# Removal of unused semaphores and of a dead parameter across the raw-engine trunk kernel (RWKV/S5 layer plus MLA layer)

A Trainium2 kernel in raw Bass, reviewed for correctness before it was run.

## The reference

~~~python
import math
import jax, jax.numpy as jnp
from jax import lax
import numpy as np
D_MODEL = 2048
BATCH = 1
SEQ = 512
DEPTH = 2
N_EVEN = (DEPTH + 1) // 2
N_ODD = DEPTH // 2
RWKV_WIDTH = D_MODEL // 2
RWKV_HEAD = 64
RWKV_HEADS = RWKV_WIDTH // RWKV_HEAD
RWKV_LORA = 64
S5_WIDTH = D_MODEL // 2
S5_GROUP = 16
S5_GROUPS = S5_WIDTH // S5_GROUP
S5_STATE = 64
A_IN = 4 * RWKV_WIDTH + 2 * RWKV_LORA
B_IN = 2 * S5_WIDTH
EVEN_IN = A_IN + B_IN
EVEN_MIX = RWKV_WIDTH + S5_WIDTH
MLA_HEADS = 16
QK_NOPE = 128
QK_ROPE = 64
V_HEAD = 128
Q_LORA = 512
KV_LORA = 512
MLA_WIDTH = MLA_HEADS * V_HEAD
ODD_IN = Q_LORA + KV_LORA + QK_ROPE + MLA_WIDTH
ROPE_BASE = 10000.0
Q_BLOCK = 128
NORM_EPS = 1e-6
LNX_EPS = 64e-5
kernel_name = 'hybrid_rwkv7_s5_mla_trunk'
def rms_norm(x, g):
    xf = x.astype(jnp.float32)
    xf = xf * lax.rsqrt(jnp.mean(xf * xf, axis=-1, keepdims=True) + NORM_EPS)
    return xf * g.astype(jnp.float32)
def ada_modulation(c, w, b):
    m = (jax.nn.silu(c.astype(jnp.float32)) @ w + b)[:, None, :]
    return m[..., :D_MODEL], m[..., D_MODEL:2 * D_MODEL], m[..., 2 * D_MODEL:]
def token_shift(p, mu):
    prev = jnp.pad(p, ((0, 0), (1, 0), (0, 0)))[:, :-1]
    return p + (prev - p) * mu
def rwkv7_time_mix(p, mu, w0, w2, a0, a2, k_k, k_a, r_k, lnx_g, lnx_b):
    bsz, seq, _ = p.shape
    W, H, N, R = RWKV_WIDTH, RWKV_HEADS, RWKV_HEAD, RWKV_LORA
    p = token_shift(p.astype(jnp.float32), mu)
    r, k, v, g = p[..., :W], p[..., W:2 * W], p[..., 2 * W:3 * W], p[..., 3 * W:4 * W]
    w_lo, a_lo = p[..., 4 * W:4 * W + R], p[..., 4 * W + R:]
    w = -jax.nn.softplus(-(w0 + jnp.tanh(w_lo) @ w2)) - 0.5
    decay = jnp.exp(-jnp.exp(w))
    a = jax.nn.sigmoid(a0 + a_lo @ a2)
    heads = lambda t: t.reshape(bsz, seq, H, N)
    kk = heads(k * k_k)
    kk = kk * lax.rsqrt(jnp.maximum(jnp.sum(kk * kk, -1, keepdims=True), 1e-24))
    k = k * (1.0 + (a - 1.0) * k_a)
    r, k, v, decay, a = heads(r), heads(k), heads(v), heads(decay), heads(a)
    def step(state, inp):
        r_t, dec_t, k_t, v_t, rem_t, rep_t = inp
        sa = jnp.einsum('bhvk,bhk->bhv', state, rem_t)
        state = (state * dec_t[:, :, None, :] + sa[..., None] * rep_t[:, :, None, :]
                 + v_t[..., None] * k_t[:, :, None, :])
        return state, jnp.einsum('bhvk,bhk->bhv', state, r_t)
    tm = lambda t: jnp.swapaxes(t, 0, 1)
    xs = (tm(r), tm(decay), tm(k), tm(v), tm(-kk), tm(kk * a))
    s0 = jnp.zeros((bsz, H, N, N), jnp.float32)
    _, y = lax.scan(step, s0, xs)
    y = tm(y)
    mean = jnp.mean(y, -1, keepdims=True)
    var = jnp.mean(jnp.square(y - mean), -1, keepdims=True)
    y = ((y - mean) * lax.rsqrt(var + LNX_EPS)).reshape(bsz, seq, W) * lnx_g + lnx_b
    bonus = jnp.sum(r * k * r_k.reshape(H, N), -1, keepdims=True) * v
    y = y + bonus.reshape(bsz, seq, W)
    return y * jax.nn.silu(g)
def complex_linear_combine(left, right):
    a1r, a1i, b1r, b1i = left
    a2r, a2i, b2r, b2i = right
    return (a2r * a1r - a2i * a1i, a2r * a1i + a2i * a1r,
            a2r * b1r - a2i * b1i + b2r, a2r * b1i + a2i * b1r + b2i)
def s5_ssm(u, lam_re, lam_im, log_dt, b_re, b_im, c_re, c_im, d, glu_w, glu_b):
    bsz, seq, _ = u.shape
    G, P, N = S5_GROUPS, S5_GROUP, S5_STATE
    u = u.astype(jnp.float32)
    ug = u.reshape(bsz, seq, G, P)
    lam_re = lam_re.astype(jnp.float32)
    lam_im = lam_im.astype(jnp.float32)
    dt = jnp.exp(log_dt.astype(jnp.float32))[:, None]
    mag = jnp.exp(lam_re * dt)
    e_re, e_im = mag * jnp.cos(lam_im * dt), mag * jnp.sin(lam_im * dt)
    den = lam_re * lam_re + lam_im * lam_im
    coef_re = ((e_re - 1.0) * lam_re + e_im * lam_im) / den
    coef_im = (e_im * lam_re - (e_re - 1.0) * lam_im) / den
    bb_re = coef_re[..., None] * b_re - coef_im[..., None] * b_im
    bb_im = coef_re[..., None] * b_im + coef_im[..., None] * b_re
    bu_re = jnp.einsum('blgp,gnp->blgn', ug, bb_re)
    bu_im = jnp.einsum('blgp,gnp->blgn', ug, bb_im)
    a_re = jnp.broadcast_to(e_re, (1, seq, G, N))
    a_im = jnp.broadcast_to(e_im, (1, seq, G, N))
    _, _, x_re, x_im = lax.associative_scan(complex_linear_combine, (a_re, a_im, bu_re, bu_im), axis=1)
    y = jnp.einsum('gpn,blgn->blgp', c_re, x_re) - jnp.einsum('gpn,blgn->blgp', c_im, x_im)
    y = y.reshape(bsz, seq, S5_WIDTH) + d * u
    y = jax.nn.gelu(y)
    return y * jax.nn.sigmoid(y @ glu_w + glu_b)
def rope_tables(positions):
    inv_freq = 1.0 / (ROPE_BASE ** (jnp.arange(0, QK_ROPE, 2, dtype=jnp.float32) / QK_ROPE))
    ang = positions.astype(jnp.float32)[..., None] * inv_freq
    return jnp.cos(ang), jnp.sin(ang)
def apply_rope(t, cos, sin):
    half = t.shape[-1] // 2
    t1, t2 = t[..., :half], t[..., half:]
    return jnp.concatenate([t1 * cos - t2 * sin, t2 * cos + t1 * sin], axis=-1)
def mla_attention(p, cos, sin, q_norm, w_q_up, kv_norm, w_kv_up):
    bsz, seq, _ = p.shape
    H = MLA_HEADS
    p = p.astype(jnp.float32)
    o1, o2, o3 = Q_LORA, Q_LORA + KV_LORA, Q_LORA + KV_LORA + QK_ROPE
    c_q, c_kv, k_pe, g = p[..., :o1], p[..., o1:o2], p[..., o2:o3], p[..., o3:]
    q = (rms_norm(c_q, q_norm) @ w_q_up).reshape(bsz, seq, H, QK_NOPE + QK_ROPE)
    kv = (rms_norm(c_kv, kv_norm) @ w_kv_up).reshape(bsz, seq, H, QK_NOPE + V_HEAD)
    q_nope = q[..., :QK_NOPE]
    q_pe = apply_rope(q[..., QK_NOPE:], cos[:, :, None], sin[:, :, None])
    k_nope, v = kv[..., :QK_NOPE], kv[..., QK_NOPE:]
    k_pe = apply_rope(k_pe, cos, sin)
    n_blk = seq // Q_BLOCK
    blocks = lambda t: jnp.moveaxis(t.reshape(bsz, n_blk, Q_BLOCK, H, t.shape[-1]), 1, 0)
    k_idx = jnp.arange(seq)
    scale = 1.0 / math.sqrt(QK_NOPE + QK_ROPE)
    def attend(inp):
        qn, qp, blk = inp
        s = (jnp.einsum('bqhd,bkhd->bhqk', qn, k_nope)
             + jnp.einsum('bqhd,bkd->bhqk', qp, k_pe)).astype(jnp.float32)
        q_idx = blk * Q_BLOCK + jnp.arange(Q_BLOCK)
        causal = q_idx[:, None] >= k_idx[None, :]
        s = jnp.where(causal, s * scale, -1e30)
        probs = jax.nn.softmax(s, axis=-1)
        return jnp.einsum('bhqk,bkhd->bqhd', probs, v)
    o = lax.map(attend, (blocks(q_nope), blocks(q_pe), jnp.arange(n_blk)))
    o = jnp.moveaxis(o, 0, 1).reshape(bsz, seq, H * V_HEAD)
    return o * jax.nn.silu(g)
def setup_inputs(seed: int = 0) -> dict:
    key = jax.random.key(seed)
    keys = jax.random.split(key, 64)
    counter = [0]
    def nk():
        counter[0] += 1
        return keys[counter[0] - 1]
    def nrm(shape, scale):
        return scale * jax.random.normal(nk(), shape, jnp.float32)
    def gain(shape):
        return 1.0 + nrm(shape, 0.05)
    def unif(shape, lo, hi):
        return jax.random.uniform(nk(), shape, jnp.float32, lo, hi)
    D, NE, NO = D_MODEL, N_EVEN, N_ODD
    x = nrm((BATCH, SEQ, D), 1.0)
    c = nrm((BATCH, D), 1.0)
    positions = (jax.random.randint(nk(), (BATCH, 1), 0, 1024, jnp.int32)
                 + jnp.arange(SEQ, dtype=jnp.int32)[None, :])
    s5_n = jnp.pi * jnp.arange(S5_STATE, dtype=jnp.float32)
    return {
        'x': x, 'c': c, 'positions': positions,
        'ev_ada_w': nrm((NE, D, 3 * D), 0.5 * D ** -0.5),
        'ev_ada_b': nrm((NE, 3 * D), 0.01),
        'ev_norm_pre': gain((NE, D)),
        'ev_norm_post': gain((NE, D)),
        'ev_w_in': nrm((NE, D, EVEN_IN), D ** -0.5),
        'ev_mu': unif((NE, A_IN), 0.0, 1.0),
        'ev_w0': unif((NE, RWKV_WIDTH), -6.0, -1.0),
        'ev_w2': nrm((NE, RWKV_LORA, RWKV_WIDTH), 0.5 * RWKV_LORA ** -0.5),
        'ev_a0': nrm((NE, RWKV_WIDTH), 0.1),
        'ev_a2': nrm((NE, RWKV_LORA, RWKV_WIDTH), 0.5 * RWKV_LORA ** -0.5),
        'ev_k_k': 0.85 + nrm((NE, RWKV_WIDTH), 0.05),
        'ev_k_a': gain((NE, RWKV_WIDTH)),
        'ev_r_k': nrm((NE, RWKV_WIDTH), 0.1),
        'ev_lnx_g': gain((NE, RWKV_WIDTH)),
        'ev_lnx_b': nrm((NE, RWKV_WIDTH), 0.01),
        'ev_lam_re': -0.5 + nrm((NE, S5_GROUPS, S5_STATE), 0.01),
        'ev_lam_im': s5_n + nrm((NE, S5_GROUPS, S5_STATE), 0.01),
        'ev_log_dt': unif((NE, S5_GROUPS), math.log(1e-3), math.log(1e-1)),
        'ev_b_re': nrm((NE, S5_GROUPS, S5_STATE, S5_GROUP), (2.0 * S5_GROUP) ** -0.5),
        'ev_b_im': nrm((NE, S5_GROUPS, S5_STATE, S5_GROUP), (2.0 * S5_GROUP) ** -0.5),
        'ev_c_re': nrm((NE, S5_GROUPS, S5_GROUP, S5_STATE), (2.0 * S5_STATE) ** -0.5),
        'ev_c_im': nrm((NE, S5_GROUPS, S5_GROUP, S5_STATE), (2.0 * S5_STATE) ** -0.5),
        'ev_d': nrm((NE, S5_WIDTH), 1.0),
        'ev_glu_w': nrm((NE, S5_WIDTH, S5_WIDTH), S5_WIDTH ** -0.5),
        'ev_glu_b': nrm((NE, S5_WIDTH), 0.01),
        'ev_w_out': nrm((NE, EVEN_MIX, D), EVEN_MIX ** -0.5),
        'od_ada_w': nrm((NO, D, 3 * D), 0.5 * D ** -0.5),
        'od_ada_b': nrm((NO, 3 * D), 0.01),
        'od_norm_pre': gain((NO, D)),
        'od_norm_post': gain((NO, D)),
        'od_w_in': nrm((NO, D, ODD_IN), D ** -0.5),
        'od_q_norm': gain((NO, Q_LORA)),
        'od_w_q_up': nrm((NO, Q_LORA, MLA_HEADS * (QK_NOPE + QK_ROPE)), Q_LORA ** -0.5),
        'od_kv_norm': gain((NO, KV_LORA)),
        'od_w_kv_up': nrm((NO, KV_LORA, MLA_HEADS * (QK_NOPE + V_HEAD)), KV_LORA ** -0.5),
        'od_w_out': nrm((NO, MLA_WIDTH, D), MLA_WIDTH ** -0.5),
    }
def reference(x, c, positions, ev_ada_w, ev_ada_b, ev_norm_pre, ev_norm_post, ev_w_in, ev_mu,
              ev_w0, ev_w2, ev_a0, ev_a2, ev_k_k, ev_k_a, ev_r_k, ev_lnx_g, ev_lnx_b,
              ev_lam_re, ev_lam_im, ev_log_dt, ev_b_re, ev_b_im, ev_c_re, ev_c_im, ev_d,
              ev_glu_w, ev_glu_b, ev_w_out, od_ada_w, od_ada_b, od_norm_pre, od_norm_post,
              od_w_in, od_q_norm, od_w_q_up, od_kv_norm, od_w_kv_up, od_w_out):
    h = x.astype(jnp.float32)
    cos, sin = rope_tables(positions)
    for i in range(DEPTH):
        j = i // 2
        if i % 2 == 0:
            shift, scale, gate = ada_modulation(c, ev_ada_w[j], ev_ada_b[j])
            z = rms_norm(h, ev_norm_pre[j]) * (1.0 + scale) + shift
            p = z @ ev_w_in[j]
            y_a = rwkv7_time_mix(p[..., :A_IN], ev_mu[j], ev_w0[j], ev_w2[j], ev_a0[j], ev_a2[j],
                                 ev_k_k[j], ev_k_a[j], ev_r_k[j], ev_lnx_g[j], ev_lnx_b[j])
            y_b = s5_ssm(p[..., A_IN:A_IN + S5_WIDTH], ev_lam_re[j], ev_lam_im[j], ev_log_dt[j],
                         ev_b_re[j], ev_b_im[j], ev_c_re[j], ev_c_im[j], ev_d[j],
                         ev_glu_w[j], ev_glu_b[j])
            y_b = y_b * jax.nn.silu(p[..., A_IN + S5_WIDTH:].astype(jnp.float32))
            y = jnp.concatenate([y_a, y_b], axis=-1) @ ev_w_out[j]
            post = ev_norm_post[j]
        else:
            shift, scale, gate = ada_modulation(c, od_ada_w[j], od_ada_b[j])
            z = rms_norm(h, od_norm_pre[j]) * (1.0 + scale) + shift
            p = z @ od_w_in[j]
            y = mla_attention(p, cos, sin, od_q_norm[j], od_w_q_up[j], od_kv_norm[j],
                              od_w_kv_up[j]) @ od_w_out[j]
            post = od_norm_post[j]
        h = h + gate * rms_norm(y, post)
    return h.astype(x.dtype)
_drawn_inputs = setup_inputs
def setup_inputs(seed=0):
    import zlib
    import numpy as np
    out = dict(_drawn_inputs(seed))
    spreads = {}
    factors = {'ev_ada_b': 4.292,
     'ev_norm_post': 3.676,
     'ev_w2': 4.727,
     'ev_a0': 5.068,
     'ev_lnx_g': 4.437,
     'ev_lnx_b': 8.0,
     'ev_lam_re': 64.0,
     'ev_lam_im': 50.72,
     'ev_log_dt': 60.384,
     'ev_b_re': 64.0,
     'ev_b_im': 64.0,
     'ev_c_re': 64.0,
     'ev_c_im': 64.0,
     'ev_glu_b': 41.262,
     'od_ada_b': 4.437,
     'od_norm_pre': 3.44,
     'od_norm_post': 3.769,
     'od_q_norm': 8.0,
     'od_kv_norm': 3.721}
    for name, (base, spread) in spreads.items():
        noise = np.random.default_rng([zlib.crc32(name.encode()), seed]).standard_normal(out[name].shape)
        drawn = base * np.exp(spread * noise) if base else spread * noise
        out[name] = __import__('jax').numpy.asarray(drawn.astype(out[name].dtype))
    for name, factor in factors.items():
        out[name] = (out[name] * factor).astype(out[name].dtype)
    return out
~~~

## The kernel before

This version passed the check below.

Parts that the change does not touch are left out, as marked.

~~~python
import concourse.bass as bass
from concourse import mybir
from contextlib import ExitStack
import numpy as np
F32 = mybir.dt.float32
F32R = mybir.dt.float32r
ALU = mybir.AluOpType
ACT = mybir.ActivationFunctionType
AX = mybir.AxisListType
P = 128
D = 2048
L = 512
KT = D // P
TT = L // P
W = D // 2
FT = W // P
HN = 64
CH = 64
NC = L // CH
LEVELS = 6
DECAY = float(np.exp(-0.5))
G, GP, NS = 64, 16, 64
T8 = P // GP
C8 = L // T8
GB = P // GP
NP = 2 * T8 + 1
MAGIC = 12582912.0
TURN = 6.283185307179586
TURN_A = 6.28125
TURN_B = TURN - TURN_A
SAFE_TURN = 6.283185
EPS = 1e-6
LNX_EPS = 64e-5
H = 16
SCALE = 192 ** -0.5
PIECE = 2048
QUARTER = 3 * D // 4
P_IN0 = 0
P_GLU = P_IN0 + 1 + 24 * 2
P_OUT0 = P_GLU + 4
P_IN1 = P_OUT0 + 16
P_UP = P_IN1 + 1 + 12 * 2
P_OUT1 = P_UP + 16
N_PIECES = P_OUT1 + 16
VECTORS = (("c", 16), ("mu", 33), ("pre0", 16), ("ab0", 32), ("w0", 8), ("a0", 8),
           ("kk", 8), ("ka", 8), ("rk", 8), ("lnxg", 8), ("lnxb", 8), ("glub", 8),
           ("pre1", 16), ("ab1", 32), ("qn", 4), ("kvn", 4))
COLS, NCOLS = {}, 0
# ... lines 49 to 67 left out
class Banks:
    def __init__(self, banks):
        self.banks, self.jobs = banks, []
    def add(self, key, reader):
        self.jobs.append((key, reader))
# ... lines 73 to 81 left out
    def bank(self, key):
        return self.banks[(self.number(key) - 1) % len(self.banks)]
    def before(self, key):
        n = self.number(key) - 1 - len(self.banks)
        return self.jobs[n][0] if n >= 0 else None
def rwkv_jobs():
    jobs = Banks(range(6))
# ... lines 89 to 138 left out
def trunk(nc, A, out):
    ctx = ExitStack()
    with ctx:
        slab_bytes = (nc.sbuf_usable_end - nc.sbuf_base - 1024) // 32 * 32
        slab = nc.alloc_sbuf_tensor("slab", [P, slab_bytes // 4], F32)
# ... lines 144 to 153 left out
        def sem(name):
            return ctx.enter_context(nc.semaphore(name))
        def dram(name, shape):
            return nc.dram_tensor(name, shape, F32).ap()
# ... lines 158 to 171 left out
        small = sb("small", [P, 16])
        gp = [sb("gp0", [P, D]), None]
        keep = top[0]
        xt = sb("xt", [P, TT, D])
# ... lines 176 to 178 left out
        gp[1] = sb("gp1", [P, D])
        lo_in = sb("lo_in", [P, L])
        shift = sb("shift", [P, 2, L + 1])
        res = [sb(f"res{s}", [P, 2, L]) for s in range(2)]
# ... lines 183 to 246 left out
        gsig = [sb(f"gsig{s}", [P, 2, L]) for s in range(2)]
        sgt = [sb(f"sgt{s}", [P, 2, L]) for s in range(2)]
        assert top[0] <= keep + 80 * 1024
        top[0] = keep2
        x6 = sb("x6", [P, TT, D])
        y6 = sb("y6", [P, TT, D])
        ztmp6 = sb("ztmp6", [P, 2, L])
        assert top[0] <= keep + 80 * 1024
        top[0] = keep2
        sg1 = sb("sg1", [P, H, L])
        key_pe = sb("key_pe", [P, L])
        rot = sb("rot", [P, L])
        rope_c = sb("rope_c", [P, 2])
        fold = sb("fold", [P, P])
        here = top[0]
        cq = sb("cq", [P, 8, L])
        ktmp = sb("ktmp", [P, L])
        pos = sb("pos", [P, L], mybir.dt.int32)
        r1, r2, rms_kv = sb("r1", [P, L]), sb("r2", [P, L]), sb("rms_kv", [P, L])
        assert top[0] <= keep + 80 * 1024
        top[0] = here
        probs = [sb(f"probs{a}", [P, TT, L]) for a in range(2)]
        qn, qp, key9 = ([sb(f"{n}{a}", [P, L]) for a in range(2)] for n in ("qn", "qp", "key"))
        v9 = sb("v9", [P, TT, 2 * P])
        assert top[0] <= keep + 80 * 1024
        top[0] = keep + 144 * 1024
        pt9 = [sb(f"pt9{n}", [P, L]) for n in range(2)]
        neg_tri = sb("neg_tri", [P, P])
        stat = sb("stat", [P, 3, 8])
        aj = attention_jobs()
        ps = [ctx.enter_context(nc.psum_tensor(f"ps{i}", [P, 512], F32)) for i in range(8)]
        def col(name, i, n=1):
            o = COLS[name][0]
            return cols[:, o + i:o + i + n]
        def rcol(name, i, j=0, step=1, rows=slice(0, P)):
            o, n = COLS[name]
            return cols[rows, o:o + n // step * step].rearrange("p (a b) -> p a b", b=step)[:, i, j:j + 1]
        raw_full = [sem(f"raw_full{s}") for s in range(2)]
        hi_ready, lo_ready, piece_used = sem("hi_ready"), sem("lo_ready"), sem("piece_used")
        phase_over = sem("phase_over")
        dve_chain, act_chain = sem("dve_chain"), sem("act_chain")
        cols_in, ident_in, x_in, gb_in = sem("cols_in"), sem("ident_in"), sem("x_in"), sem("gb_in")
        consts_set, csilu_set = sem("consts_set"), sem("csilu_set")
        ada_full = [sem(f"ada_full{s}") for s in range(2)]
        ada_used = sem("ada_used")
        acc_ready, mod_sums, mod_ready = sem("acc_ready"), sem("mod_sums"), sem("mod_ready")
        x_normed, x_turned, z_scaled = sem("x_normed"), sem("x_turned"), sem("z_scaled")
        z_ready, zbank_free = sem("z_ready"), sem("zbank_free")
        sq_done, root_done = sem("sq_done"), sem("root_done")
        proj_out = sem("proj_out")
        mixed = sem("mixed")
        tanh_done = sem("tanh_done")
        res_stored = [sem(f"res_stored{s}") for s in range(2)]
        u_stored = [sem(f"u_stored{s}") for s in range(2)]
        mask_in = sem("mask_in")
        pair_in = [sem(f"pair_in{u}") for u in range(2)]
        r_job, r_dve, r_act = sem("r_job"), sem("r_dve"), sem("r_act")
        key_squared, cum_done, exp_done, norm_max = (sem(n) for n in (
            "key_squared", "cum_done", "exp_done", "norm_max"))
        norm_root, bonus_in, operands, v_blocks, state_zero = (sem(n) for n in (
            "norm_root", "bonus_in", "operands", "v_blocks", "state_zero"))
        y_out, y_centred, y_squared, y_root = (sem(n) for n in (
            "y_out", "y_centred", "y_squared", "y_root"))
        y_ready, y_copied = sem("y_ready"), sem("y_copied")
        mix_stored = sem("mix_stored")
        s5_in, ucm_in, kpad_ready, u_grouped = sem("s5_in"), sem("ucm_in"), sem("kpad_ready"), sem("u_grouped")
        s_job, s_dve, s_act = sem("s_job"), sem("s_dve"), sem("s_act")
        s5_angle, s5_sine, s5_mag = sem("s5_angle"), sem("s5_sine"), sem("s5_mag")
        w_ready, x_ready, w3_in = sem("w_ready"), sem("x_ready"), sem("w3_in")
        gy_stored, gy_in, sgt_in = sem("gy_stored"), sem("gy_in"), [sem(f"sgt_in{s}") for s in range(2)]
        gy_split, glu_out, glu_mixed = sem("gy_split"), sem("glu_out"), sem("glu_mixed")
        glu_stored = [sem(f"glu_stored{s}") for s in range(2)]
        mix_in, mix_split, out_read, h_in = (sem(n) for n in ("mix_in", "mix_split", "out_read", "h_in"))
        y_finished, h_ready, h_stored = sem("y_finished"), sem("h_ready"), sem("h_stored")
        rope_in, angle, rope_sine, rot_ready = (sem(n) for n in (
            "rope_in", "angle", "rope_sine", "rot_ready"))
        in1_read, key_rotated, key_folded, key_ready = (sem(n) for n in (
            "in1_read", "key_rotated", "key_folded", "key_ready"))
        c_squared, c_summed, c_root, c_split = (sem(n) for n in (
            "c_squared", "c_summed", "c_root", "c_split"))
        a_job, a_act, a_dve = sem("a_job"), sem("a_act"), sem("a_dve")
        max_ready, probs_ready, o_ready, o_read = (sem(n) for n in (
            "max_ready", "probs_ready", "o_ready", "o_read"))
        attended = sem("attended")
        block = ctx.enter_context(nc.Block())
        def load_piece(sp, k, n):
            s = n % 2
            if isinstance(k, int) and k == 0 and n < 2:
                pass
            else:
                sp.wait_ge(hi_ready, k * 2 + (n - 1))
                sp.wait_ge(lo_ready, k * 2 + (n - 1))
            sp.dma_start(raw[s][:, :], A["ws"][k + n // 2, s]).then_inc(raw_full[s], 16)
        def split_hi(act, k, n):
            s = n % 2
            act.wait_ge(raw_full[s], k * 16 + (n // 2 + 1) * 16)
            if not (isinstance(k, int) and k == 0 and n < 2):
                act.wait_ge(piece_used, k * 2 + (n - 1))
            act.activation(whi[s][:, :], raw[s][:, :], ACT.Copy).then_inc(hi_ready, 1)
        def split_lo(pool, k, n):
            s = n % 2
            pool.wait_ge(hi_ready, k * 2 + (n + 1))
            pool.tensor_tensor(wlo[s][:, :], raw[s][:, :], whi[s][:, :].bitcast(F32),
                               ALU.subtract).then_inc(lo_ready, 1)
        def piece_ready(pe, k, n):
            pe.wait_ge(hi_ready, k * 2 + (n + 1))
            pe.wait_ge(lo_ready, k * 2 + (n + 1))
        def over(eng, n):
            eng.drain().then_inc(phase_over, 1)
            eng.wait_ge(phase_over, 3 * n)
        def load_ada(sp, layer, k, q):
            s = q % 2
            if not (isinstance(k, int) and k == 0 and q < 2 and layer == 0):
                sp.wait_ge(ada_used, k * 4 + (64 * layer + q - 1))
            sp.dma_start(ada[s][:, :], A["ada"][layer, k, q]).then_inc(ada_full[s], 16)
        @block.sync
        def _(sp):
            sp.dma_start(cols[:, :], A["cols"]).then_inc(cols_in, 16)
            sp.dma_start(ident[:, :], A["ident"]).then_inc(ident_in, 16)
            for q in range(4):
                load_ada(sp, 0, 0, q)
            sp.dma_start(xt[:, :, :], A["x"].rearrange("(a p) d -> p a d", p=P)).then_inc(x_in, 16)
            with sp.Fori(1, KT) as k:
                for q in range(4):
                    load_ada(sp, 0, k, q)
            load_piece(sp, 0, 0)
            load_piece(sp, 0, 1)
            load_piece(sp, 0, 2)
            sp.wait_ge(phase_over, 3)
            sp.dma_start(post_b[:, :], A["rows"][3].partition_broadcast(P)).then_inc(gb_in, 16)
            sp.dma_start(gp[1][:, :], A["rows"][2].partition_broadcast(P)).then_inc(gb_in, 16)
# ... lines 378 to 432 left out
            with sp.Fori(0, 8) as k:
                load_piece(sp, k, P_OUT0 + 2)
                load_piece(sp, k, P_OUT0 + 3)
            sp.wait_ge(h_ready, 1)
            sp.dma_start(h1_d.rearrange("(a p) d -> p a d", p=P), x6[:, :, :]).then_inc(h_stored, 16)
            sp.wait_ge(phase_over, 3 * 10)
            sp.wait_ge(h_stored, 16)
            sp.dma_start(pos[:, :], A["pos"].partition_broadcast(P)).then_inc(rope_in, 16)
            sp.dma_start(rope_c[:, :], A["rope_c"]).then_inc(rope_in, 16)
            sp.dma_start(fold[:, :], A["fold"]).then_inc(rope_in, 16)
            sp.dma_start(neg_tri[:, :], A["neg_tri"]).then_inc(rope_in, 16)
            load_piece(sp, 0, P_IN1 + 2)
            with sp.Fori(0, 12) as k:
# ... lines 446 to 452 left out
            with sp.Fori(0, 7) as k:
                load_piece(sp, k, P_OUT1 + 2)
                load_piece(sp, k, P_OUT1 + 3)
            sp.wait_ge(h_ready, 2)
            sp.dma_start(out[0].rearrange("(a p) d -> p a d", p=P), x6[:, :, :]).then_inc(h_stored, 16)
            sp.wait_ge(h_stored, 32)
        @block.gpsimd
        def _(pool):
            pool.memset(ones[:, :], 1.0).then_inc(consts_set, 1)
            with pool.Fori(0, N_PIECES // 2) as k:
                split_lo(pool, k, 0)
                split_lo(pool, k, 1)
        @block.scalar
        def _(act):
            ch = Chain(act, act_chain)
            act.dma_start(post_b[:, :], A["rows"][1].partition_broadcast(P)).then_inc(gb_in, 16)
            act.dma_start(gp[0][:, :], A["rows"][0].partition_broadcast(P)).then_inc(gb_in, 16)
            act.wait_ge(cols_in, 16)
            act.activation(csilu[:, :], col("c", 0, 16), ACT.Silu).then_inc(csilu_set, 1)
            def norm_stage(layer, xt, ztmp):
                if layer == 0:
                    act.wait_ge(x_in, 16)
                else:
                    act.wait_ge(h_ready, 1)
                for t in range(TT):
                    ch(act.activation(zl[:, 4 * t:4 * t + 4, :].rearrange("p a b -> p (a b)"), xt[:, t, :],
                                      ACT.Square, accum_out=small[:, t:t + 1]))
                ch.wait()
                act.activation(small[:, 4:8], small[:, 0:4], ACT.Sqrt, bias=EPS,
                               scale=1.0 / D).then_inc(root_done, 1)
                act.wait_ge(mod_ready, layer + 1)
                for k in range(KT):
                    act.wait_ge(x_turned, KT * layer + k + 1)
                    if k >= 2:
                        act.wait_ge(z_ready, KT * layer + k - 1)
                    act.activation(ztmp[:, k % 2, :], ps[2 + k % 2][:, :], ACT.Identity,
                                   bias=modc[layer][:, k:k + 1],
                                   scale=modc[layer][:, 16 + k:17 + k]).then_inc(z_scaled, 1)
            norm_stage(0, xt, ztmp)
            split_hi(act, 0, 0)
            over(act, 1)
            split_hi(act, 0, 1)
            act.wait_ge(piece_used, 1)
            act.activation(shift[:, 0, 1:257], ps[7][:, 0:256], ACT.Copy).then_inc(proj_out, 1)
            act.activation(shift[:, 0, 257:], ps[7][:, 256:], ACT.Copy).then_inc(proj_out, 1)
            split_hi(act, 0, 2)
            act.wait_ge(mixed, 1)
            act.activation(lo_in[0:64, :], lo_in[0:64, :], ACT.Tanh).then_inc(tanh_done, 1)
            def copy_group(k, u):
                split_hi(act, k * 2, 2 * u + 3)
                split_hi(act, k * 2, 2 * u + 4)
                act.wait_ge(piece_used, k * 4 + (2 * u + 3))
                act.wait_ge(mixed, k * 2 + (u + 1))
                ch(act.activation(shift[:, 0, 1:], ps[2 * u][:, :], ACT.Copy))
                act.activation(shift[:, 1, 1:], ps[2 * u + 1][:, :], ACT.Copy).then_inc(proj_out, 1)
            def store_group(k, u, silu):
                act.wait_ge(mixed, k * 2 + (u + 2))
                if silu:
                    ch(act.activation(res[u][:, :, :], res[u][:, :, :], ACT.Silu))
                    ch.wait()
                act.dma_start(mixed_d[k * 2 + u].rearrange("j p t -> p j t"),
                              res[u][:, :, :]).then_inc(res_stored[u], 16)
            with act.Fori(0, 6) as k:
                ch.enter(k, 2)
                for u in range(2):
                    copy_group(k, u)
                    store_group(k, u, False)
                ch.leave(6)
            with act.Fori(6, 8) as k:
                ch.enter(k, 4, 6)
                for u in range(2):
                    copy_group(k, u)
                    store_group(k, u, True)
                ch.leave(2)
            def u_group(k, u, first):
                split_hi(act, k * 2, 2 * u + 3)
                split_hi(act, k * 2, 2 * u + 4)
                act.wait_ge(piece_used, k * 4 + (2 * u + 3))
                if not first:
                    act.wait_ge(u_stored[u], (k - 8) * 16)
                for t in range(TT):
                    o = act.activation(ures[u][:, t, :], ps[4 - 4 * u + t][:, 0:256], ACT.Copy)
                    if t < TT - 1:
                        ch(o)
                o.then_inc(proj_out, 1)
                ch.wait()
                act.wait_ge(proj_out, k * 2 + (u + 3))
                act.dma_start(u_d.rearrange("(a p) (g w) -> g p a w", p=P, w=256)[(k - 8) * 2 + u],
                              ures[u][:, :, :]).then_inc(u_stored[u], 16)
            for k in range(8, 10):
                for u in range(2):
                    u_group(k, u, k == 8)
            for k in range(10, 12):
                for u in range(2):
                    if k * 4 + 2 * u + 4 < P_GLU:
# ... lines 548 to 686 left out
            def out_stage(layer):
# ... lines 688 to 702 left out
                act.activation(small[:, 4:8], small[:, 0:4], ACT.Sqrt, bias=EPS,
                               scale=1.0 / D).then_inc(root_done, 1)
            for h in range(2):
                split_hi(act, 0, P_OUT0 + h)
# ... lines 707 to 709 left out
            over(act, 10)
            act.wait_ge(angle, 1)
            act.activation(r2[:, :], r1[:, :], ACT.Sin, scale=SAFE_TURN / 2).then_inc(rope_sine, 1)
            act.wait_ge(rope_sine, 1)
            act.activation(r1[:, :], r1[:, :], ACT.Sin, scale=SAFE_TURN).then_inc(rope_sine, 1)
            for h in range(3):
                split_hi(act, 0, P_IN1 + h)
            act.sem_inc(in1_read, 2)
            def in1_group(k, u, to, func):
                for h in range(2):
                    split_hi(act, k * 2, P_IN1 + 3 + 2 * u + h)
                act.wait_ge(piece_used, k * 4 + (P_IN1 + 3 + 2 * u))
                ch(act.activation(to[0], ps[2 * u][:, :], func))
                act.activation(to[1], ps[2 * u + 1][:, :], func).then_inc(in1_read, 1)
            with act.Fori(0, 2) as k:
                ch.enter(k, 2)
# ... lines 726 to 772 left out
        def _(pe):
# ... lines 774 to 812 left out
            turn_x(0, xt)
            pe.wait_ge(z_ready, KT)
            over(pe, 1)
            piece_ready(pe, 0, 0)
# ... lines 817 to 845 left out
            with pe.Fori(0, FT // 2) as k:
# ... lines 847 to 851 left out
                def bank(key, *needs):
                    old = rj.before(key)
                    has_read(*needs, *([] if old is None else [old]))
                    return ps[rj.bank(key)]
                def mm(out_ap, a, b, start, stop):
                    return pe.matmul(out_ap, a, b, start=start, stop=stop)
                for u in range(2):
                    pe.wait_ge(pair_in[u], k * 48 + 48)
                    for n, x in enumerate(("decay", "rate")):
                        b = bank((x, u))
                        mm(b[:, :], lora[u][:, n, :], lo_in[:, :], True, True).then_inc(r_job, 1)
                for u in range(2):
                    b = bank(("norm", u))
# ... lines 865 to 949 left out
            with pe.Fori(0, FT) as b:
# ... lines 951 to 955 left out
                def bank5(key, *needs):
                    old = sj.before(key)
                    read5(*needs, *([] if old is None else [old]))
                    return ps[sj.bank(key)]
                p = bank5("uc")
# ... lines 961 to 1040 left out
            turn_x(1, x6)
            pe.wait_ge(z_ready, 2 * KT)
            over(pe, 10)
            piece_ready(pe, 0, P_IN1)
            half_tile(ps[7][:, :], P_IN1 % 2, 0, 0, P, KT).then_inc(piece_used, 1)
            pe.wait_ge(key_rotated, 1)
            pe.matmul(ps[6][:, :], fold[:, :], ktmp[:, :], start=True, stop=True).then_inc(key_folded, 1)
            with pe.Fori(0, 6) as k:
                for u in range(2):
                    pe.wait_ge(in1_read, k * 2 + (u + 1))
                    group(k * 2, P_IN1 + 1 + 2 * u, 2 * u)
            over(pe, 11)
# ... lines 1053 to 1057 left out
            with pe.Fori(0, H // 2) as k:
# ... lines 1059 to 1064 left out
                def bank9(key, *needs):
                    old, counts = aj.before(key), {"dve": [], "act": []}
                    for x in (*needs, *([old] if old else [])):
                        counts[aj.reader(x)].append(aj.total(aj.reader(x)) + aj.reads(x))
                    if old is None:
                        x = aj.jobs[aj.number(key) - 1 - len(aj.banks)][0]
                        counts[aj.reader(x)].append(aj.reads(x))
                    for who, count in (("dve", a_dve), ("act", a_act)):
# ... lines 1073 to 1110 left out
                        w, q = (b + 1) * P, slice(b * P, (b + 1) * P)
                        p = bank9(("s", a, b), ("qn", a), ("qp", a), ("key", a))
                        first = pe.matmul(p[:, 0:w], qn[a][:, q], key9[a][:, 0:w], start=True, stop=False)
                        if a == 0 and b == 0:
                            first.then_inc(piece_used, 1)
                        pe.matmul(p[:, q], ident[:, :], neg_tri[:, :], start=False, stop=False,
                                  skip_group_check=True)
                        pe.matmul(p[:, 0:w], qp[a][:, q], key_pe[:, 0:w], start=False, stop=True)\
                          .then_inc(a_job, 1)
                def turn_probs(i):
                    a, b = divmod(i, TT)
                    p = bank9(("pt", a, b))
                    pe.wait_ge(probs_ready, k * 8 + (i + 1))
                    for n in range(b + 1):
                        last = pe.transpose(p[:, n * P:(n + 1) * P], probs[a][:, b, n * P:(n + 1) * P],
                                            ident[:, :])
                    last.then_inc(a_job, 1)
                def weigh(i):
                    a, b = divmod(i, TT)
                    if b == 0:
                        pe.wait_ge(o_read, k * 2 + (a + 1))
                    read9(("pt", a, b))
                    for n in range(b + 1):
                        last = pe.matmul(ps[6 + a][:, b * P:(b + 1) * P], v9[:, n, a * P:(a + 1) * P],
                                         pt9[i % 2][:, n * P:(n + 1) * P], start=(n == 0), stop=(n == b))
                    if b == TT - 1:
                        last.then_inc(o_ready, 1)
                turn_probs(0)
                for i in range(1, 8):
                    turn_probs(i)
                    weigh(i - 1)
                weigh(7)
            over(pe, 12)
            out_gemm(1, P_OUT1)
            over(pe, 13)
        @block.vector
        def _(dve):
            ch = Chain(dve, dve_chain)
            ch(dve.memset(acc[:, :, :], 0.0))
            dve.wait_ge(csilu_set, 1)
            ch.wait()
            def add_ada(layer, k, q):
                dve.wait_ge(ada_full[q % 2], k * 32 + (512 * layer + 16 * (q // 2) + 16))
                dve.scalar_tensor_tensor(acc[:, q, :], ada[q % 2][:, :], csilu[:, k:k + 1] if
                                         isinstance(k, int) else
                                         csilu[:, :].rearrange("p (a b) -> p a b", b=1)[:, k, :],
                                         acc[:, q, :], ALU.mult, ALU.add).then_inc(ada_used, 1)
            def mod_finish(layer, banks):
                if layer == 1:
                    dve.wait_ge(gb_in, 64)
                else:
                    dve.wait_ge(gb_in, 32)
                dve.wait_ge(mod_sums, layer + 1)
                m = modc[layer]
                ch(dve.tensor_tensor(m[:, :], ps[0][:, 0:32], col(f"ab{layer}", 0, 32), ALU.add))
                for j in range(4):
                    ch(dve.tensor_tensor(gp[layer][:, j * 512:(j + 1) * 512], ps[4 + j][:, :],
                                         gp[layer][:, j * 512:(j + 1) * 512], ALU.add))
                ch.wait()
                ch(dve.scalar_tensor_tensor(m[:, 16:32], m[:, 16:32], 1.0, col(f"pre{layer}", 0, 16),
                                            ALU.add, ALU.mult))
                ch(dve.tensor_tensor(gp[layer][:, :], gp[layer][:, :], post_b[:, :], ALU.mult))
                ch.wait()
                dve.sem_inc(mod_ready, 1)
            def norm_x(layer, xt):
                dve.wait_ge(root_done, 2 * layer + 1)
                ch(dve.reciprocal(small[:, 8:12], small[:, 4:8]))
                ch.wait()
                for t in range(TT):
                    o = dve.tensor_scalar(xt[:, t, :], xt[:, t, :], small[:, 8 + t:9 + t], None,
                                          ALU.mult)
                    if t < TT - 1:
                        ch(o)
                ch.wait()
                o.then_inc(x_normed, 1)
            def split_z(layer, ztmp):
                for k in range(KT):
                    dve.wait_ge(z_scaled, KT * layer + k + 1)
                    ch(dve.tensor_copy(zh[:, k, :], ztmp[:, k % 2, :]))
                    ch.wait()
                    dve.tensor_tensor(zl[:, k, :], ztmp[:, k % 2, :], zh[:, k, :].bitcast(F32),
                                      ALU.subtract).then_inc(z_ready, 1)
            for q in range(4):
                add_ada(0, 0, q)
            norm_x(0, xt)
            with dve.Fori(1, KT) as k:
                for q in range(4):
                    add_ada(0, k, q)
            dve.wait_ge(ada_used, 4 * KT)
            dve.sem_inc(acc_ready, 1)
            mod_finish(0, None)
            split_z(0, ztmp)
            over(dve, 1)
            ch(dve.memset(shift[:, :, 0:1], 0.0))
            ch(dve.memset(acc[:, :, :], 0.0))
            ch.wait()
            def mix(j, out_ap, mu, o_inc=None):
                ch(dve.tensor_tensor(out_ap, shift[:, j, 0:L], shift[:, j, 1:], ALU.subtract))
                ch.wait()
                return dve.scalar_tensor_tensor(out_ap, out_ap, mu, shift[:, j, 1:],
                                                ALU.mult, ALU.add)
            dve.wait_ge(proj_out, 2)
            mix(0, lo_in[:, :], col("mu", 32)).then_inc(mixed, 1)
            def mix_group(k, u, first):
                dve.wait_ge(proj_out, k * 2 + (u + 3))
                if not first:
                    dve.wait_ge(res_stored[u], k * 16)
                ch(mix(0, res[u][:, 0, :], rcol("mu", k, 2 * u, 4)))
                mix(1, res[u][:, 1, :], rcol("mu", k, 2 * u + 1, 4)).then_inc(mixed, 1)
            def turn(k, first):
                ch.enter(k, 6, 0 if first else 1)
                for u in range(2):
                    for q in range(4):
                        add_ada(1, k * 2 + u, q)
                    mix_group(k, u, first)
                ch.leave(1 if first else 7)
            turn(0, True)
            with dve.Fori(1, 8) as k:
                turn(k, False)
            dve.wait_ge(ada_used, 8 * KT)
            dve.sem_inc(acc_ready, 1)
            mod_finish(1, None)
            over(dve, 2)
            for u in range(2):
                for b in (b_d, k_d, v_d):
                    dve.memset(b[u][:, :, :], 0.0).then_inc(state_zero, 1)
                ch(dve.memset(ra[u][:, :, :], 0.0))
                ch(dve.memset(grow[u][:, :, 0:1], 1.0))
            ch.wait()
            dve.wait_ge(state_zero, 6)
            dve.wait_ge(mask_in, 64)
            def rwkv_turn(k):
                def read(key):
                    dve.wait_ge(r_job, k * len(rj.jobs) + rj.number(key))
                    return ps[rj.bank(key)]
                chunks = lambda ap: ap.rearrange("p (c t) -> p c t", c=NC)
                for u in range(2):
                    dve.memset(state[u][:, 0, :], 0.0).then_inc(state_zero, 1)
                for u in range(2):
                    b = read(("norm", u))
                    ch(dve.tensor_scalar(root[u][:, :], b[:, :], 1e-24, None, ALU.max))
                    ch.wait()
                    dve.sem_inc(norm_max, 1)
                    dve.sem_inc(r_dve, 1)
                for u in range(2):
                    dve.wait_ge(r_act, k * rj.total("act") + rj.reads(("decay", u)))
                    ch(dve.tensor_scalar(cum[u][:, :], cum[u][:, :], -DECAY, None, ALU.mult))
                    ch.wait()
                    dve.tensor_tensor_scan(cum[u][:, :], starts[:, :], cum[u][:, :], 0.0,
                                           ALU.mult, ALU.add).then_inc(cum_done, 1)
                for u in range(2):
                    r, key, v = (rkv[u][:, n, :] for n in range(3))
                    dve.wait_ge(norm_root, k * 2 + (u + 1))
                    dve.wait_ge(r_act, k * rj.total("act") + rj.reads(("rate", u)))
                    ch(dve.reciprocal(root[u][:, :], root[u][:, :]))
                    ch(dve.tensor_scalar(bv[u][:, :], rate[u][:, :], -1.0, rcol("ka", k, u, 2),
                                         ALU.add, ALU.mult))
                    ch.wait()
                    ch(dve.scalar_tensor_tensor(kn[u][:, :], key, rcol("kk", k, u, 2),
                                                root[u][:, :], ALU.mult, ALU.mult))
                    ch(dve.scalar_tensor_tensor(kp[u][:, :], bv[u][:, :], 1.0, key,
                                                ALU.add, ALU.mult))
                    ch.wait()
                    ch(dve.scalar_tensor_tensor(bonus[u][:, :], r, rcol("rk", k, u, 2),
                                                kp[u][:, :], ALU.mult, ALU.mult))
                    ch(dve.tensor_tensor(bv[u][:, :], kn[u][:, :], rate[u][:, :], ALU.mult))
                    ch.wait()
                    dve.sem_inc(bonus_in, 1)
                for u in range(2):
# ... lines 1280 to 1326 left out
                for c in range(NC):
                    for u in range(2):
                        b = read(("s", c, u))
                        dve.tensor_scalar(state[u][:, (c + 1) % 2, :], b[:, 0:P],
                                          grow[u][:, c, CH:], None, ALU.mult).then_inc(r_dve, 1)
                for u in range(2):
                    dve.wait_ge(y_out, k * 2 + (u + 1))
# ... lines 1334 to 1362 left out
            def tt(o, a, b, op):
                do(dve.tensor_tensor(o, a, b, op))
            def ts(o, a, s1, op0, s2=None, op1=ALU.bypass):
                do(dve.tensor_scalar(o, a, s1, s2, op0, op1))
            def fraction(x, tmp):
# ... lines 1368 to 1517 left out
            def add_residual(layer):
                dve.wait_ge(root_done, 2 * layer + 2)
                ch(dve.reciprocal(small[:, 8:12], small[:, 4:8]))
                ch.wait()
# ... lines 1522 to 1527 left out
                ch.wait()
                dve.sem_inc(h_ready, 1)
            dve.wait_ge(mix_in, 16)
            split_mix(0, lambda kt: y6[:, :, :].rearrange("p a (b t) -> p (a b) t", t=L)[:, kt, :])
            add_residual(0)
            over(dve, 9)
            dve.wait_ge(h_stored, 16)
            norm_x(1, x6)
            split_z(1, ztmp6)
            over(dve, 10)
            dve.wait_ge(rope_in, 64)
            do(dve.tensor_copy(r1[:, :], pos[:, :]))
            ts(r1[:, :], r1[:, :], rope_c[:, 0:1], ALU.mult)
            to_turns(r1[:, :], r2[:, :])
            dve.sem_inc(angle, 1)
            dve.wait_ge(rope_sine, 2)
            tt(r2[:, :], r2[:, :], r2[:, :], ALU.mult)
            ts(rot[0:64, :], r2[0:64, :], -2.0, ALU.mult, 1.0, ALU.add)
            ts(rot[64:, :], r1[64:, :], rope_c[64:, 1:2], ALU.mult)
            dve.wait_ge(piece_used, P_IN1 + 1)
            dve.tensor_tensor(ktmp[:, :], ps[7][:, :], rot[:, :], ALU.mult).then_inc(key_rotated, 1)
            dve.wait_ge(key_folded, 1)
            do(dve.tensor_copy(key_pe[:, :], ps[6][:, :]))
            over(dve, 11)
# ... lines 1552 to 1564 left out
            def attention_turn(k):
# ... lines 1566 to 1571 left out
                for i in range(10):
                    if i < 8:
                        a, b = divmod(i, TT)
                        p = job(("s", a, b))
                        do(dve.tensor_reduce(stat[:, 0, i:i + 1], p[:, 0:(b + 1) * P], AX.X, ALU.max))
                        do(dve.tensor_scalar(stat[:, 0, i:i + 1], stat[:, 0, i:i + 1], -SCALE, None,
                                             ALU.mult))
                        dve.sem_inc(max_ready, 1)
                    if i >= 2:
# ... lines 1581 to 1584 left out
                        pr = probs[a][:, b, 0:(b + 1) * P]
                        dve.tensor_scalar(pr, pr, stat[:, 2, n:n + 1], None, ALU.mult)\
                           .then_inc(probs_ready, 1)
                for i in range(8):
# ... lines 1589 to 1653 left out
def rotary_layout():
# ... lines 1655 to 1657 left out
    return {"rope_c": np.stack([freq, sign], 1).astype(np.float32),
            "fold": (i[:, None] % 64 == i[None] % 64).astype(np.float32),
            "neg_tri": np.where(i[None] > i[:, None], -1e30, 0).astype(np.float32)}
def lora_and_masks(f):
    w2, a2 = (f(n)[0].reshape(64, FT // 2, 2, P).transpose(1, 2, 0, 3) for n in ("ev_w2", "ev_a2"))
# ... lines 1663 to 1665 left out
    head, t = i // CH, i % CH
    tri = np.concatenate([t[:, None] <= np.arange(CH)[None],
                          (head[:, None] == head[None]) & (t[:, None] < t[None])], 1)
    corner = np.stack([(i[:, None] // (2 * m) == i[None] // (2 * m)) & (i[:, None] // m % 2 == 1)
                       & (i[None] // m % 2 == 0) for m in (2 ** n for n in range(LEVELS))], 1)
    return {"lora": lora, "tri": tri.astype(np.float32), "corner": corner.astype(np.float32),
            "blk1": (head[:, None] == head[None]).astype(np.float32),
            "starts": np.tile((np.arange(L) % CH != 0).astype(np.float32), (P, 1))}
def s5_layout(f):
# ... lines 1675 to 1683 left out
    return {"lam": np.ascontiguousarray(lam), "bc": np.ascontiguousarray(bc), "swap": swap,
            "sign": np.stack([half, -half], 1), "expo": np.tile(expo, (P, 1)),
            "count": np.tile(np.arange(C8, dtype=np.float32), (P, 1)), "d": f("ev_d")[0]}
def kernel(**inputs):
# ... lines 1688 to 1691 left out
    for name, a in arrange({n: np.asarray(a) for n, a in inputs.items()}).items():
        a = np.ascontiguousarray(a)
        arrays[f"in_{name}_dram"] = a
        aps[name] = nc.dram_tensor(f"in_{name}_dram", a.shape, mybir.dt.from_np(a.dtype),
                                   kind="ExternalInput").ap()
    out = nc.dram_tensor("out_0_dram", (1, L, D), F32, kind="ExternalOutput").ap()
# ... lines 1698 to 1701 left out
~~~

## The change

The change tidies the synchronisation bookkeeping of the kernel. It drops semaphores that nothing waits on (`zbank_free`, `sq_done`, `tanh_done`, `y_finished`, `rot_ready`, `key_ready`, `attended`) together with the one increment that fed such a semaphore. It also removes the unused `banks` argument of `mod_finish`. The order between engines stays with the remaining semaphores and the `over` phase barriers, so the arithmetic and the schedule are meant to be unchanged.

~~~diff
--- before.py
+++ after.py
@@ -290,13 +290,11 @@
         ada_full = [sem(f"ada_full{s}") for s in range(2)]
         ada_used = sem("ada_used")
         acc_ready, mod_sums, mod_ready = sem("acc_ready"), sem("mod_sums"), sem("mod_ready")
         x_normed, x_turned, z_scaled = sem("x_normed"), sem("x_turned"), sem("z_scaled")
-        z_ready, zbank_free = sem("z_ready"), sem("zbank_free")
-        sq_done, root_done = sem("sq_done"), sem("root_done")
+        z_ready, root_done = sem("z_ready"), sem("root_done")
         proj_out = sem("proj_out")
         mixed = sem("mixed")
-        tanh_done = sem("tanh_done")
         res_stored = [sem(f"res_stored{s}") for s in range(2)]
         u_stored = [sem(f"u_stored{s}") for s in range(2)]
         mask_in = sem("mask_in")
         pair_in = [sem(f"pair_in{u}") for u in range(2)]
@@ -316,19 +314,17 @@
         gy_stored, gy_in, sgt_in = sem("gy_stored"), sem("gy_in"), [sem(f"sgt_in{s}") for s in range(2)]
         gy_split, glu_out, glu_mixed = sem("gy_split"), sem("glu_out"), sem("glu_mixed")
         glu_stored = [sem(f"glu_stored{s}") for s in range(2)]
         mix_in, mix_split, out_read, h_in = (sem(n) for n in ("mix_in", "mix_split", "out_read", "h_in"))
-        y_finished, h_ready, h_stored = sem("y_finished"), sem("h_ready"), sem("h_stored")
-        rope_in, angle, rope_sine, rot_ready = (sem(n) for n in (
-            "rope_in", "angle", "rope_sine", "rot_ready"))
-        in1_read, key_rotated, key_folded, key_ready = (sem(n) for n in (
-            "in1_read", "key_rotated", "key_folded", "key_ready"))
+        h_ready, h_stored = sem("h_ready"), sem("h_stored")
+        rope_in, angle, rope_sine = sem("rope_in"), sem("angle"), sem("rope_sine")
+        in1_read, key_rotated, key_folded = (sem(n) for n in (
+            "in1_read", "key_rotated", "key_folded"))
         c_squared, c_summed, c_root, c_split = (sem(n) for n in (
             "c_squared", "c_summed", "c_root", "c_split"))
         a_job, a_act, a_dve = sem("a_job"), sem("a_act"), sem("a_dve")
         max_ready, probs_ready, o_ready, o_read = (sem(n) for n in (
             "max_ready", "probs_ready", "o_ready", "o_read"))
-        attended = sem("attended")
         block = ctx.enter_context(nc.Block())
         def load_piece(sp, k, n):
             s = n % 2
             if isinstance(k, int) and k == 0 and n < 2:
@@ -496,9 +492,9 @@
             act.activation(shift[:, 0, 1:257], ps[7][:, 0:256], ACT.Copy).then_inc(proj_out, 1)
             act.activation(shift[:, 0, 257:], ps[7][:, 256:], ACT.Copy).then_inc(proj_out, 1)
             split_hi(act, 0, 2)
             act.wait_ge(mixed, 1)
-            act.activation(lo_in[0:64, :], lo_in[0:64, :], ACT.Tanh).then_inc(tanh_done, 1)
+            act.activation(lo_in[0:64, :], lo_in[0:64, :], ACT.Tanh)
             def copy_group(k, u):
                 split_hi(act, k * 2, 2 * u + 3)
                 split_hi(act, k * 2, 2 * u + 4)
                 act.wait_ge(piece_used, k * 4 + (2 * u + 3))
@@ -1154,9 +1150,9 @@
                 dve.scalar_tensor_tensor(acc[:, q, :], ada[q % 2][:, :], csilu[:, k:k + 1] if
                                          isinstance(k, int) else
                                          csilu[:, :].rearrange("p (a b) -> p a b", b=1)[:, k, :],
                                          acc[:, q, :], ALU.mult, ALU.add).then_inc(ada_used, 1)
-            def mod_finish(layer, banks):
+            def mod_finish(layer):
                 if layer == 1:
                     dve.wait_ge(gb_in, 64)
                 else:
                     dve.wait_ge(gb_in, 32)
@@ -1197,9 +1193,9 @@
                 for q in range(4):
                     add_ada(0, k, q)
             dve.wait_ge(ada_used, 4 * KT)
             dve.sem_inc(acc_ready, 1)
-            mod_finish(0, None)
+            mod_finish(0)
             split_z(0, ztmp)
             over(dve, 1)
             ch(dve.memset(shift[:, :, 0:1], 0.0))
             ch(dve.memset(acc[:, :, :], 0.0))
@@ -1228,9 +1224,9 @@
             with dve.Fori(1, 8) as k:
                 turn(k, False)
             dve.wait_ge(ada_used, 8 * KT)
             dve.sem_inc(acc_ready, 1)
-            mod_finish(1, None)
+            mod_finish(1)
             over(dve, 2)
             for u in range(2):
                 for b in (b_d, k_d, v_d):
                     dve.memset(b[u][:, :, :], 0.0).then_inc(state_zero, 1)
~~~

## The check

The check is the build for the chip, then a run in the instruction-level simulator with its race detector on. The run must end, and the outputs must be finite and agree with the reference within bounds. The ways it can end:

A. it passes
B. a data race: two accesses to the same memory (SBUF, PSUM or DRAM) that nothing orders, a PSUM bank conflict among them
C. a semaphore race: a wait that different increments can meet, or an increment or clear that is not ordered with a wait and can change what the wait sees
D. deadlock or hang: instructions wait on each other for ever, whether the build finds the cycle, the simulator stops, or the run times out
E. NaN or inf turns up in an output or on the way
F. wrong values: finite, but they differ from the reference by more than the check allows
G. a read of memory that was never written or still holds another tile's data, or an access out of bounds
H. the build refuses the kernel: no space, an operand or instruction that the hardware rules do not allow, or a check of the builder such as low-precision accumulation
I. the chip stops the program with an error

## The review, before the run

**The Tanh on `lo_in` (least trusted place).** This is the only engine instruction that changes: `act.activation(lo_in[0:64, :], lo_in[0:64, :], ACT.Tanh)` loses `.then_inc(tanh_done, 1)`.

- Writer before it: DVE's `mix(0, lo_in[:, :], col("mu", 32)).then_inc(mixed, 1)`. ScalarE waits `mixed >= 1`, so the in-place read and write are ordered after DVE's write. `mix_group` writes only `res[u]`, so DVE does not touch `lo_in` again in that phase.
- Reader after it: PE's `mm(b[:, :], lora[u][:, n, :], lo_in[:, :], True, True)` in the RWKV phase, which follows barrier 2.
- Barrier 2 is `eng.drain().then_inc(phase_over, 1)` followed by `eng.wait_ge(phase_over, 3 * n)`, so PE needs 6 increments, two each from PE, ScalarE and DVE. ScalarE's second increment sits on a drain issued after the Tanh. The Trainium skill's PSUM page says a drain waits for the engine to go fully idle, so the Tanh has landed before PE reads.
- An increment with no waiter creates no order. If nothing waited on `tanh_done`, the old version had this same drain edge and passed. Removing the increment cannot remove an edge.
- No later ScalarE instruction shown in this phase reads `lo_in`. The following `split_hi` and `copy_group` touch `raw`, `whi` and `shift`.

**Chain counts.** The Tanh was never wrapped in `ch(...)`, so `act_chain` totals and the numbers given to `ch.enter(k, 2)`, `ch.leave(6)`, `ch.enter(k, 4, 6)` and `ch.leave(2)` do not move.

**`mixed` and `proj_out`.** Neither changes. The two half copies still give `proj_out` = 2 for DVE's `wait_ge(proj_out, 2)`. The lo mix gives `mixed` = 1, which satisfies `copy_group(0, 0)` at `0*2 + 0 + 1`. `mix_group(0, 0)` then waits for 3, reached by the next copy.

**Dangling names.** A surviving use of a removed name would be a Python NameError at build.
- None of the seven names appears in the visible code outside its declaration and the Tanh increment.
- The hidden stretches cannot be read. For six of the names the diff removes declarations only, which fits names that were never used.
- A hidden `pe.wait_ge(tanh_done, 1)` near the RWKV loop is the remaining risk. It would be redundant after barrier 2, and a deliberate removal would have dropped it.

**Tuple unpacking.** Checked by arity:
- `z_ready, root_done` takes two.
- `h_ready, h_stored` takes two.
- `rope_in, angle, rope_sine` takes three.
- `in1_read, key_rotated, key_folded` takes three from a three-name generator.

Every surviving semaphore in those groups is still created exactly once.

**Still-used neighbours.**
- `root_done`: waited as `2*layer + 1` and `2*layer + 2`.
- `rope_sine`: waited at 1 by ScalarE and 2 by DVE.
- `key_rotated` and `key_folded`: PE and DVE handshake around `ktmp` and `ps[6]`.
- `h_stored`: waited at 16, then 32.
- `in1_read`: seeded with `sem_inc(in1_read, 2)`.

All are kept, with unchanged increments.

**`mod_finish(layer)`.** The whole body is visible and never reads `banks`; it uses `ps[0]` and `ps[4 + j]` directly. There are two layers, and both calls, `mod_finish(0)` and `mod_finish(1)`, are updated.

**Semaphore numbering and count.** Seven fewer are allocated, so pressure only falls. Nothing shown addresses a semaphore by index.

**Buffers, PSUM banks, numerics.** No address, shape, dtype, matmul flag or bank assignment changes. The SBUF layout and its asserts are untouched, and the values must match the passing version bit for bit.

**Build rule for an instruction with no semaphore update.** Instructions without one already exist, for example PE's `pe.matmul(p[:, q], ident[:, :], neg_tri[:, :], ...)`. A missing update is therefore not refused in general.

Chances: A 93%, B 3%, C 0.5%, D 0.5%, E 0.3%, F 0.5%, G 0.2%, H 1.8%, I 0.2%.

Forecast: A

## The result

The version passed the check.

## Which parts matter

Each of these was run through the same check:

- the change without its part at lines 294 to 298 (from `z_ready, zbank_free = sem("z_ready"), sem("zbank_free")`) of the kernel before: passed the check
- the change without its part at lines 320 to 324 (from `y_finished, h_ready, h_stored = sem("y_finished"), sem("h_ready"), sem`) of the kernel before: passed the check
- the change without its part at lines 330 to 330 (from `attended = sem("attended")`) of the kernel before: passed the check

## Why

The change leaves every ordering edge and every number in place. The runs shown agree with that.

**The Tanh.** This is the only engine instruction that changes. It becomes `act.activation(lo_in[0:64, :], lo_in[0:64, :], ACT.Tanh)` with no increment.
- Its input is ordered by `act.wait_ge(mixed, 1)`. The only printed increment that can bring `mixed` to 1 is DVE's `mix(0, lo_in[:, :], col("mu", 32)).then_inc(mixed, 1)`, which comes first in DVE's code.
- Its output is read by PE in `mm(b[:, :], lora[u][:, n, :], lo_in[:, :], True, True)`. By the numbering pattern that read lies behind barrier 2, although `over(dve, 2)` is the only barrier-2 call printed.
- `over` is `eng.drain().then_inc(phase_over, 1)` and then `eng.wait_ge(phase_over, 3 * n)`. An engine gives its third increment only after passing the wait for 6. A count of 6 therefore means two from each of PE, ScalarE and DVE. ScalarE's second drain comes after the Tanh in its stream.

**No waiter on `tanh_done`.** Two runs settle this together.
- In the full change the name no longer exists, so any use that the build executes would raise a NameError. The build went through.
- With the part at lines 294 to 298 left out, `tanh_done` is still declared but nothing shown increments it. A wait for 1 would have hung, and that run passed.

**The other six names.** `zbank_free` and `sq_done` go in the part at 294 to 298, `y_finished`, `rot_ready` and `key_ready` in the part at 320 to 324, and `attended` at 330. Each part was left out in turn and each run passed, so the result does not depend on whether these semaphores are allocated. The full pass shows that no executed line names them.

**The rewritten tuples.** Arity matches: `z_ready, root_done` gets two semaphores, `rope_in, angle, rope_sine` three, and `in1_read, key_rotated, key_folded` three from a generator over three names. Leaving one extra name in that generator would have raised an unpacking error at build (not run).

**`mod_finish`.** Its body never reads `banks`, and both calls were changed. A leftover `mod_finish(1, None)` would have raised a TypeError at build (not run).

**The nearby slip that would matter.** Three and four lines above the Tanh sit `.then_inc(proj_out, 1)` on the two half copies of `ps[7]`. Suppose the second were dropped.
- ScalarE would reach `act.wait_ge(mixed, 1)`, with its next `proj_out` increment further down in `copy_group`.
- DVE would stand at `dve.wait_ge(proj_out, 2)`, ahead of the mix that increments `mixed`.
- Each would wait for the other for ever (not run).

**Not settled.** No run isolates the Tanh increment or the `mod_finish` edit while keeping the rest of the change. That the drain and barrier 2 order the Tanh before PE's read is inferred from the code, and other edges in lines left out may order it too.

## On a chip

The drain in `over` orders the Tanh before PE's read of `lo_in`; the Trainium skill's PSUM page says a drain waits for the engine to go fully idle, so the order should hold on silicon. Nothing shown is a chip run, so how the chip's activation tables and its split-precision matmuls compare with the reference stays open, as it did before the change.

## The review in hindsight

The review was right. The deciding step was to treat the Tanh as the only changed engine instruction and to find another edge for it: "An increment with no waiter creates no order." It then closed the arity of each tuple and both `mod_finish` calls by line.

It named a hidden `pe.wait_ge(tanh_done, 1)` as the remaining risk. The passing build and the run with lines 294 to 298 left out now exclude that.

One step was firmer than the printed code allows. It said that PE's read "follows barrier 2". Only `over(dve, 2)` is printed; the place of PE's call was inferred from the numbering. The inference fits the result but was not marked as one. The place of ScalarE's second drain does follow from the printed code: `over(act, 1)` stands above the Tanh with no other `over` between them.

## What to carry to other kernels

When a change deletes a semaphore, list its waits first. With no wait, an increment on a compute instruction such as the Tanh ordered nothing, so any real edge is elsewhere and must be found and named, as with the drain and barrier here; if none is found, the kernel may have had a race already. Then check what the edit can break at build: leftover uses of the name, tuple arity and every call of a changed signature. Compare the neighbouring increments too, since losing one that does have a waiter changes a count.
